# A change to a kernel

A Trainium2 kernel in raw Bass. Each change is traced through the code before it is run; then its result is given, and at the end why.

## The inputs

From the reference program:

~~~python
D_MODEL = 1024
BATCH = 1
SEQ = 256
DEPTH = 2
N_META = 16
LRU_WIDTH = D_MODEL
LRU_HEADS = 4
LRU_BLOCK = LRU_WIDTH // LRU_HEADS
LRU_C = 8.0
CONV_WIDTH = 4
GDN_HEADS = 8
GDN_HEAD_DIM = 128
GDN_WIDTH = GDN_HEADS * GDN_HEAD_DIM
GDN_CHUNK = 64
AB_SPLITS = (LRU_WIDTH, 2 * LRU_WIDTH, 2 * LRU_WIDTH + 3 * GDN_WIDTH,
             2 * LRU_WIDTH + 4 * GDN_WIDTH, 2 * LRU_WIDTH + 4 * GDN_WIDTH + GDN_HEADS)
AB_IN_COLS = 2 * LRU_WIDTH + 4 * GDN_WIDTH + 2 * GDN_HEADS
AB_MIX_WIDTH = LRU_WIDTH + GDN_WIDTH
S5_GROUP = 16
S5_STATE = 64
S5_GROUPS = D_MODEL // S5_GROUP
N_EXPERTS = 64
TOP_K = 8
N_GROUPS = 8
TOPK_GROUPS = 4
EXPERT_FF = 256
SHARED_FF = 256
ROUTED_SCALE = 2.5
ALPHA = (2.0 * DEPTH) ** 0.25
BETA = (8.0 * DEPTH) ** -0.25
N_EVEN = (DEPTH + 1) // 2
N_ODD = DEPTH // 2
LN_EPS = 1e-5
NORM_EPS = 1e-6
kernel_name = 'hybrid_rglru_gdn_s5_moe_deepnorm'
~~~

The reference program's inputs, by name, type and shape:

~~~text
x: float32 [1, 256, 1024]
meta_tokens: float32 [16, 1024]
ab_w_in: float32 [1, 1024, 6160]
ab_conv_w: float32 [1, 4, 1024]
ab_conv_b: float32 [1, 1024]
lru_w_r: float32 [1, 4, 256, 256]
lru_b_r: float32 [1, 1024]
lru_w_i: float32 [1, 4, 256, 256]
lru_b_i: float32 [1, 1024]
lru_lambda: float32 [1, 1024]
gdn_conv_w: float32 [1, 4, 3072]
gdn_a_log: float32 [1, 8]
gdn_dt_bias: float32 [1, 8]
gdn_norm_w: float32 [1, 128]
ab_w_out: float32 [1, 2048, 1024]
s5_lambda_re: float32 [1, 64, 64]
s5_lambda_im: float32 [1, 64, 64]
s5_log_dt: float32 [1, 64]
s5_b_re: float32 [1, 64, 64, 16]
s5_b_im: float32 [1, 64, 64, 16]
s5_c_re: float32 [1, 64, 16, 64]
s5_c_im: float32 [1, 64, 16, 64]
s5_d: float32 [1, 1024]
s5_w_out: float32 [1, 1024, 2048]
moe_w_router: float32 [2, 1024, 64]
moe_router_bias: float32 [2, 64]
moe_w_gate: float32 [2, 64, 1024, 256]
moe_w_up: float32 [2, 64, 1024, 256]
moe_w_down: float32 [2, 64, 256, 1024]
moe_shared_w_gate: float32 [2, 1024, 256]
moe_shared_w_up: float32 [2, 1024, 256]
moe_shared_w_down: float32 [2, 256, 1024]
ln_mix_g: float32 [2, 1024]
ln_mix_b: float32 [2, 1024]
ln_ffn_g: float32 [2, 1024]
ln_ffn_b: float32 [2, 1024]
~~~

## The kernel

This version passes the check below. Parts that the changes do not touch are left out, as marked.

~~~python
import math
from contextlib import ExitStack
import numpy as np
import concourse.bass as bass
from concourse import mybir
ALU = mybir.AluOpType
ACT = mybir.ActivationFunctionType
AX_X = mybir.AxisListType.X
F32 = mybir.dt.float32
I32 = mybir.dt.int32
U32 = mybir.dt.uint32
P = 128
# ... lines 13 to 15 left out
T = META + SEQ
DC = D // P
DEPTH = 2
# ... lines 19 to 27 left out
CHUNKS = ((0, META), (META, P), (META + P, P))
LEVELS = 6
HALF = P // 2
# ... lines 31 to 36 left out
E = 64
# ... lines 38 to 40 left out
AHEAD = 3
# ... lines 42 to 50 left out
WIDTHS = (2, 2, 4, 4) + 14 * (2,) + (4,) + 5 * (2,) + (4, 2, 4)
STARTS = [sum(WIDTHS[:i]) for i in range(len(WIDTHS))]
UNITS = [range(j, j + n) for j, n in zip(STARTS, WIDTHS)]
PAIR_RANKS = sum(n for n in WIDTHS if n == 2)
def first_rank(i):
    same = sum(n for n in WIDTHS[:i] if n == WIDTHS[i])
# ... lines 57 to 73 left out
def times_loaded(layer, j, among=range(E)):
    same = [n for n in among if SLOT_OF[n] == SLOT_OF[j]]
# ... lines 76 to 97 left out
        self.eng, self.sem, self.n = eng, sem, 0
# ... lines 99 to 102 left out
class Signals:
# ... lines 104 to 107 left out
    def __call__(self, name):
        self.held.append(self.nc.alloc_semaphore(self.prefix + name, num=self.numbers[len(self.held)]))
# ... lines 110 to 120 left out
    odd, even, both = free[:ODD_STAGE], free[ODD_STAGE:-EXCHANGE], free[-EXCHANGE:]
# ... lines 122 to 140 left out
        mm = pe.matmul(out, lru_w[:, g, m // 2, q, (m % 2) * P:(m % 2 + 1) * P], mem["xa"][:, 2 * (m // 2) + q, :],
                       start=(q == 0), stop=(q == 1))
# ... lines 143 to 145 left out
def in_projection(nc, k, ctx, mem):
# ... lines 147 to 154 left out
    with ExitStack() as inner:
        sem = inner.enter_context(Signals(nc, mem["numbers"]["odd"]))
        upper, low = mem["upper"], mem["route_consts"]
        ps, sums = mem["bank"][0:4], mem["bank"][4:6]
        sq = inner.enter_context(nc.sbuf_tensor("qk_squares", [P, 4, T], F32))
        root = inner.enter_context(nc.sbuf_tensor("qk_roots", [P, T], F32))
        small = inner.enter_context(nc.sbuf_tensor("decay_scratch", [BD_ROWS, 5, T], F32))
# ... lines 162 to 168 left out
        decayed, rows_out, rows_in = sem("decays_done"), sem("head_rows_stored"), sem("head_rows_spread")
        squared, summed, rooted, normed = sem("qk_squared"), sem("qk_summed"), sem("qk_rooted"), sem("qk_normed")
# ... lines 171 to 202 left out
        with nc.Block(no_gpsimd_drain=True) as block:
# ... lines 204 to 322 left out
            def _(act):
# ... lines 324 to 331 left out
                for n in range(N + 2):
# ... lines 333 to 335 left out
                    if n < N:
                        m, src = IN_ORDER[n], ps[place(n) % 4][:, 0:T]
                        act.wait_ge(proj_done, place(n) + 1)
                        if n in conv_at:
                            tap = CONV - 1
                            if m < 24:
                                act.activation(qkv[:, m, :], src, ACT.Identity,
                                               scale=conv_w[:, m, tap:tap + 1]).then_inc(started, 1)
                            else:
                                act.activation(xa[:, m - 32, :], src, ACT.Identity,
                                               scale=conv_w[:, m - 8, tap:tap + 1], bias=conv_b[:, m - 32:m - 31]).then_inc(started, 1)
# ... lines 347 to 358 left out
                    if n in (10, 18, 26, 34):
# ... lines 360 to 364 left out
                        act.activation(root[:], sums[g % 2][:, 0:T], ACT.Sqrt, scale=float(P) if q else 1.0,
                                       bias=eps[:, q:q + 1]).then_inc(rooted, 1)
# ... lines 367 to 401 left out
            def _(dve):
# ... lines 403 to 433 left out
                for cs, n in enumerate(conv_at):
# ... lines 435 to 454 left out
                    if n in norms_at:
                        g = norms_at.index(n)
                        dve.wait_ge(rows_in, norms_in[g])
                        normal = qkv[:, 4 * g:4 * g + 4, :]
                        dve.tensor_tensor(normal, normal, norms[g], ALU.mult).then_inc(normed, 1)
                    if n in (40, 44):
                        half = slice(n - 40, n - 36)
                        dve.wait_ge(normed, 2)
                        dve.wait_ge(rows_in, beta_in)
                        dve.tensor_tensor(kb_o[:, half], kb_o[:, half], keys[:, half], ALU.mult)
                dve.wait_ge(rows_in, decays_in)
def group_mixers(nc, k, ctx, mem):
    qkv, xa, y, ring = mem["qkv"], mem["xa"], mem["y"], mem["dense"]
    ident, ident2, offmask, causal = mem["ident"], mem["ident2"], mem["offmask"], mem["causal"]
    keys, queries, values = qkv[:, 0:8, :], qkv[:, 8:16, :], qkv[:, 16:24, :]
    gb, kb = mem["gb"], mem["kb_o"]
    JOIN, AHEAD = LEVELS, 6
    SETS = [(1, 0, 4), (1, 4, 4), (2, 0, 4), (2, 4, 4), (0, 0, 8)]
    with ExitStack() as inner:
        sem = inner.enter_context(Signals(nc, mem["numbers"]["even"]))
        sb = lambda name, shape: inner.enter_context(nc.sbuf_tensor(name, shape, F32))
        bank = mem["bank"]
# ... lines 477 to 496 left out
        S = flat_values[:, 0:HEADS * P].rearrange("p (h d) -> p h d", h=HEADS)
# ... lines 498 to 522 left out
        masked = [w for w in work if w[0] < LEVELS]
        width = lambda s: HALF if s < 4 else META
        heads = lambda s: SETS[s][2]
        halves = (slice(0, HALF), slice(HALF, P))
# ... lines 527 to 534 left out
        with nc.Block(no_gpsimd_drain=True) as block:
            @block.sync
            def _(sp):
# ... lines 538 to 548 left out
                for name in EXPERT_CONSTS:
                    sp.dma_start(mem[name][:], k[name]).then_inc(mem["expert_consts"], 16)
# ... lines 551 to 560 left out
            def _(pe):
# ... lines 562 to 573 left out
                for i in range(12):
                    cc, q, half = i // 4, i // 2 % 2, i % 2
                    t0, n = CHUNKS[cc]
# ... lines 577 to 582 left out
                for s, (cc, h0, nh) in enumerate(SETS):
                    t0, n = CHUNKS[cc]
# ... lines 585 to 644 left out
                def solve_rhs(i):
                    cc, half = rec[i]
                    t0, n = CHUNKS[cc]
# ... lines 648 to 656 left out
                def new_values(i):
                    cc, half = rec[i]
                    t0, n = CHUNKS[cc]
# ... lines 660 to 671 left out
                def outputs(i):
                    cc, half = rec[i]
                    t0, n = CHUNKS[cc]
# ... lines 675 to 779 left out
            def _(act):
                for i in range(16):
                    act.wait_ge(*((mem["gates_ahead"], i + 1) if i < GATES_AHEAD else (s_lg, i - GATES_AHEAD + 1)))
                    act.activation(gates[:, i, :], lru_gate_bank(mem, i), ACT.Tanh, scale=0.5,
                                   bias=mem["lru_b"][:, i:i + 1]).then_inc(s_gate, 1)
# ... lines 785 to 797 left out
                for c in range(DC):
                    act.wait_ge(s_u, c + 1)
                    act.activation(lru_t[:, c, :], gates[:, c, :], ACT.Tanh, scale=c8[:, c:c + 1],
                                   bias=c8[:, c:c + 1]).then_inc(s_th, 1)
                act.wait_ge(s_th, DC)
                for c in range(DC):
                    act.activation(gates[:, c, :], gates[:, c, :], ACT.Exp, scale=c8[:, c:c + 1],
                                   bias=c8[:, c:c + 1]).then_inc(s_th, 1)
                act.wait_ge(s_th, 2 * DC)
                act.wait_ge(s_kk, 2 * len(SETS))
                def values_in(i):
# ... lines 809 to 814 left out
                    act.copy(vn[0:n, half, :], bank[value_bank(i)][0:n, :]).then_inc(s_vnc, 1)
                def roots(i):
# ... lines 817 to 824 left out
                    act.activation(o_rt[0:n, cc, hs], o_sq[0:n, cc, hs], ACT.Sqrt, scale=1.0 / P,
                                   bias=mem["eps"][0:n, 0:1]).then_inc(s_rt, 1)
                def state_in(i):
                    act.wait_ge(s_s, i + 1)
                    act.copy(S[:, 4 * i:4 * i + 4, :], bank[6 + i][:].rearrange("p (h d) -> p h d", h=4)).then_inc(s_sc, 1)
                for i, (lv, s) in enumerate(work):
# ... lines 831 to 839 left out
                    act.copy(T1[rows, i % 2, cols], bank[i % 2][rows, cols]).then_inc(s_t1c, 1)
# ... lines 841 to 843 left out
                    if i % 3 == 0 and 0 < i <= 3 * DC:
                        c = i // 3 - 1
                        act.wait_ge(s_m, c + 1)
                        act.activation(lru_t[:, c, :], lru_t[:, c, :], ACT.Sqrt, scale=-0.25).then_inc(s_sqrt, 1)
# ... lines 848 to 890 left out
            def _(dve):
# ... lines 892 to 905 left out
                for s, (cc, h0, nh) in enumerate(SETS):
                    t0, n = CHUNKS[cc]
# ... lines 908 to 918 left out
                for i in range(12):
                    cc, q, half = i // 4, i // 2 % 2, i % 2
                    t0, n = CHUNKS[cc]
# ... lines 922 to 1022 left out
                def gate_rows(i):
                    cc, half = rec[i]
                    t0, n = CHUNKS[cc]
# ... lines 1026 to 1091 left out
EXPERT_CONSTS = ("sort_par", "unit_first", "spread_pos", "slot_id", "tok", "pair_base")
# ... lines 1093 to 1111 left out
def layer_norm(mem, sem, sb):
    hN, acc, ones, ln, eps = mem["hT"], mem["acc"], mem["ones"], mem["ln_par"], mem["eps"]
    sums, sqs = mem["bank"][0:2]
    sq, mean, rstd = sb("ln_sq", [P, DC, T]), sb("ln_mean", [P, T]), sb("ln_rstd", [P, T])
    meaned, centred, squared, sq_summed, logged, rooted, scaled, out = (sem(f"ln_{n}") for n in (
# ... lines 1117 to 1122 left out
    def scalar(act):
        for c in range(DC):
            act.wait_ge(centred, c + 1)
            act.activation(sq[:, c, :], hN[:, c, :], ACT.Square).then_inc(squared, 1)
        act.wait_ge(sq_summed, 1)
        act.activation(rstd[:], sqs[:, 0:T], ACT.Ln, scale=1.0 / D, bias=eps[:, 2:3]).then_inc(logged, 1)
        act.wait_ge(logged, 1)
        act.activation(rstd[:], rstd[:], ACT.Exp, scale=-0.5).then_inc(rooted, 1)
        for c in range(DC):
            gain, shift = (ln[:, (2 + i) * DC + c:(2 + i) * DC + c + 1] for i in range(2))
            act.wait_ge(scaled, c + 1)
            act.activation(hN[:, c, :], hN[:, c, :], ACT.Identity, scale=gain, bias=shift).then_inc(out, 1)
    def vector(dve):
        dve.tensor_scalar(mean[:], sums[:, 0:T], 1.0 / D, None, ALU.mult).then_inc(meaned, 1)
        dve.wait_ge(meaned, 1)
        for c in range(DC):
            dve.tensor_tensor(hN[:, c, :], acc[:, c, :], mean[:], ALU.subtract).then_inc(centred, 1)
        dve.wait_ge(rooted, 1)
        for c in range(DC):
            dve.tensor_tensor(hN[:, c, :], hN[:, c, :], rstd[:], ALU.mult).then_inc(scaled, 1)
# ... lines 1143 to 1145 left out
def expert_exchange(nc, mem, layer, held):
    W = T - first_token(layer)
    sem = held.enter_context(Signals(nc, mem["numbers"]["exchange"], f"x{layer}_", layer == DEPTH - 1))
    sb = lambda name, shape, dt=F32: held.enter_context(nc.sbuf_tensor(f"x{layer}_{name}", shape, dt))
    ex = {"xg": sb("xg", [P, 2, D]), "selw": sb("selw", [P, AHEAD, P]), "gsb": sb("gsb", [P, 2, W]), "hit": sb("hit", [P, W]),
          "sg": sb("sg", [P, 4, W]), "idf": sb("idf", [P, 1]), "idx": sb("idx", [P, 4, 1], I32)}
    for name in ("xg_zero", "going", "unit_selected", "rows_broadcast", "gates_in", "scatter_ready", "index_summed",
                 "index_ready"):
        ex[name] = sem(name)
# ... lines 1155 to 1158 left out
        mem["gate_up_5"] = sb("gate_up_5", [P, GATE_UP])
# ... lines 1160 to 1162 left out
def shared_half(pe, mem, ex, hN, bank, j, cs=range(DC)):
    q, m = divmod(j, FC)
    W, w_gu = hN.shape[-1], shared_weights(mem)[0]
    for c in cs:
        mm = pe.matmul(bank[:, 0:W], w_gu[:, c, q * FF + m * P:q * FF + (m + 1) * P], hN[:, c, :],
                       start=(c == 0), stop=(c == DC - 1))
    if cs[-1] == DC - 1:
        mm.then_inc(ex["sh_gu"], 1)
# ... lines 1171 to 1178 left out
def is_wide(i):
    return int(len(UNITS[i]) == 4)
def select_unit(dve, mem, ex, i, shift):
    dve.tensor_scalar(ex["selw"][:, i % AHEAD, :], mem["spread_pos"][:, is_wide(i), :], shift, None,
                      ALU.is_equal).then_inc(ex["unit_selected"], 1)
def spread_unit(pe, mem, ex, i, banks, W):
    pe.wait_ge(ex["unit_selected"], i + 1)
    selw, pg = ex["selw"][:, i % AHEAD, :], mem["pg"]
    pe.matmul(banks[0][:, 0:W], selw[0:E], pg[0:E, 0:W], start=True, stop=True)
    pe.matmul(banks[1][:, 0:W], selw[E:], pg[E:, 0:W], start=True, stop=True).then_inc(ex["rows_broadcast"], 1)
def gates_in(act, ex, i, banks, W):
    act.wait_ge(ex["rows_broadcast"], i + 1)
    if i >= 2:
        act.wait_ge(ex["scatter_ready"], i - 1)
    act.copy(ex["gsb"][:, i % 2], banks[1][:, 0:W]).then_inc(ex["gates_in"], 1)
def place_unit(dve, mem, ex, i, banks, W):
    scatter_unit(dve, mem, ex, i, banks, W)
    locate_unit(dve, mem, ex, i, banks, W)
def scatter_unit(dve, mem, ex, i, banks, W):
    dve.wait_ge(ex["gates_in"], i + 1)
    mine = mem["slot_id"][:, is_wide(i):is_wide(i) + 1]
    dve.scalar_tensor_tensor(out=ex["sg"][:, i % 4, :], in0=banks[0][:, 0:W], scalar=mine, in1=ex["gsb"][:, i % 2],
                             op0=ALU.is_equal, op1=ALU.mult).then_inc(ex["scatter_ready"], 1)
def locate_unit(dve, mem, ex, i, banks, W):
    dve.wait_ge(ex["rows_broadcast"], i + 1)
    mine = mem["slot_id"][:, is_wide(i):is_wide(i) + 1]
    if i > 0:
        dve.wait_ge(ex["index_ready"], i)
    dve.scalar_tensor_tensor(out=ex["hit"][:], in0=banks[0][:, 0:W], scalar=mine, in1=mem["tok"][:, 0:W],
                             op0=ALU.is_equal, op1=ALU.mult, accum_out=ex["idf"][:]).then_inc(ex["index_summed"], 1)
    dve.wait_ge(ex["index_summed"], i + 1)
    if i >= 4:
        dve.wait_ge(ex["gathered"][i % 2], 16 * ((i - 4) // 2 + 1))
    dve.tensor_scalar_add(ex["idx"][:, i % 4, :], ex["idf"][:], OUTSIDE).then_inc(ex["index_ready"], 1)
def gather(pool, mem, ex, i):
    pool.wait_ge(ex["index_ready"], i + 1)
    pool.sem_inc(ex["going"], 1)
    pool.indirect_dma_start(
        out=ex["xg"][:, i % 2, :], out_offset=None, in_=mem["rows_dram"],
        in_offset=bass.IndirectOffsetOnAxis(ap=ex["idx"][:, i % 4, :], axis=0),
        bounds_check=T - 1, oob_is_err=False).then_inc(ex["gathered"][i % 2], 16)
def norm_and_route(nc, k, mem, layer, ex):
    first, tiles = first_token(layer), token_tiles(layer)
    W, NT = T - first, len(tiles)
    hN, ident, pg, ones, ln, eps = mem["hT"][:, :, first:], mem["ident"], mem["pg"], mem["ones"], mem["ln_par"], mem["eps"]
    with ExitStack() as inner:
# ... lines 1225 to 1231 stand in the diff
        key_ps, sort_ps = bank[5], bank[3]
        sq, mean, rstd = mem["acc"][:, :, 0:W], sb("mean", [P, W]), sb("rstd", [P, W])
        rows = rows_of(mem["acc"], 2)
        tail = sb("rows_tail", [META, D]) if NT > 2 else None
        row_tile = lambda tt: rows[:, tt, :] if tt < 2 else tail[:]
# ... lines 1237 to 1244 stand in the diff
        m8 = sb("m8", [P, NT * GROUPS, 8])
        gs, g8, gm = (sb(n, [P, NT, GROUPS]) for n in ("gs", "g8", "gm"))
        t8, ws = sb("t8", [P, NT, 8]), sb("ws", [P, NT])
        maskT = sb("maskT", [E, W])
        cm, key, rank, extra = (sb(n, [E, 1]) for n in ("cm", "key", "rank", "extra"))
        keys, above, at_rank = (sb(n, [E, E]) for n in ("keys", "above", "at_rank"))
        row, rank2 = sb("row", [1, E]), sb("rank2", [P, 1])
        sort = mem["sort_par"]
        key_off, number, ranks, twice, extras = (sort[:, a:b] for a, b in (
            (0, 1), (1, 2), (2, 2 + E), (2 + E, 2 + E + P), (2 + E + P, 2 + 2 * E + P)))
        ahead, warm = halves_ahead(layer), sb("warm", [1, 1])
        loaded, gu_ready = mem["router_loaded"], mem["shared_gate_up_ready"]
        meaned, centred, squared, sq_summed, sd_ready, rooted, scaled, out = (sem(n) for n in (
            "meaned", "centred", "squared", "sq_summed", "deviation", "rooted", "scaled", "normed"))
        weighed, biased, bias_in, logits, logit_in, scored = (sem(n) for n in (
            "weights_scaled", "bias_summed", "bias_in", "logits_summed", "logits_scaled", "scored"))
        score_turned, rows_t, rows_c, stored = sem("scores_turned"), sem("rows_turned"), sem("rows_copied"), mem["rows_stored"]
        step_s, selected, gated, ranked, masked, placed = (sem(n) for n in (
            "step", "selected", "gated", "ranked", "mask_in", "placed"))
# ... lines 1264 to 1269 stand in the diff
            @block.sync
            def _(sp):
                load_shared_down(sp, k, mem, layer)
                sp.wait_ge(asked, layer + 1)
                sp.wait_ge(ordered, 1)
                load_expert(sp, k, mem, layer, FIXED)
            @block.gpsimd
            def _(pool):
                pool.memset(ex["xg"][:], 0.0).then_inc(ex["xg_zero"], 1)
# ... lines 1279 to 1284 stand in the diff
                pool.wait_ge(stored, 16 * sum(len(token_tiles(la)) for la in range(layer + 1)))
                pool.wait_ge(ex["xg_zero"], 1)
                for i in range(2):
                    gather(pool, mem, ex, i)
                    pool.sem_inc(asked, 1)
            @block.tensor
# ... lines 1291 to 1297 stand in the diff
                    mm = pe.matmul(sqs[:, 0:W], ones[:], sq[:, c, :], start=(c == 0), stop=(c == DC - 1))
# ... lines 1299 to 1313 stand in the diff
                    pe.wait_ge(out, 4 * half + 4)
                    if i == 3:
                        pe.wait_ge(bias_in, 1)
                    elif i >= 4:
                        pe.wait_ge(rows_c, i - 3)
                    for c in range(4):
                        mm = pe.transpose(row_ps[i][0:n, c * P:(c + 1) * P], hN[:, 4 * half + c, t0:t0 + n], ident[:])
                    mm.then_inc(rows_t, 1)
                for i in range(2 * NT):
# ... lines 1323 to 1360 stand in the diff
                    act.activation(sq[:, c, :], hN[:, c, :], ACT.Square).then_inc(squared, 1)
# ... lines 1362 to 1384 stand in the diff
            def _(dve):
                step = Chain(dve, step_s)
                link = step.done
                dve.tensor_scalar(mean[:], sums[:, 0:W], 1.0 / D, None, ALU.mult).then_inc(meaned, 1)
                dve.wait_ge(meaned, 1)
                for c in range(DC):
# ... lines 1391 to 1409 stand in the diff
                    ins = dve.max(out=m8[:, i, :], in_=bi[:, i // GROUPS, (i % GROUPS) * 8:(i % GROUPS + 1) * 8])
                link(ins)
                gsf = gs[:].rearrange("p t g -> p (t g)")
                link(dve.tensor_tensor(gsf, m8[:, :, 0], m8[:, :, 1], ALU.add))
                for tt in range(NT):
                    ins = dve.max(out=g8[:, tt, :], in_=gs[:, tt, :])
                link(ins)
                link(dve.memset(g8[:, :, TOP_GROUPS:], 3e30))
                for tt in range(NT):
                    ins = dve.match_replace(out=gm[:, tt, :], in_to_replace=g8[:, tt, :], in_values=gs[:, tt, :],
                                            imm_value=-3e30)
# ... lines 1421 to 1423 left out
                link(dve.scalar_tensor_tensor(out=flat(mb),
                                              in0=gm[:].rearrange("p t g -> p (t g)").unsqueeze(2).broadcast_to(
                                                  [P, NT * GROUPS, 8]),
                                              scalar=-2e30, in1=flat(bi), op0=ALU.mult, op1=ALU.add))
                for tt in range(NT):
                    ins = dve.max(out=t8[:, tt, :], in_=mb[:, tt, :])
                link(ins)
                for tt in range(NT):
                    ins = dve.match_replace(out=mr[:, tt, :], in_to_replace=t8[:, tt, :], in_values=mb[:, tt, :],
                                            imm_value=-3e30)
                link(ins)
                dve.tensor_tensor(sel, mr[:], mb[:], ALU.not_equal).then_inc(selected, 1)
                dve.wait_ge(selected, 1)
                link(dve.tensor_tensor(gt, sc, sel, ALU.mult))
                link(dve.tensor_reduce(ws[:], gt, AX_X, ALU.add))
# ... lines 1439 to 1463 stand in the diff
                for i in range(2):
                    scatter_unit(dve, mem, ex, i, spread_ps[i], W)
                link(dve.tensor_copy(rank2[:], sort_ps[:, 2 * E:2 * E + 1]))
                dve.tensor_scalar(mem["unit_shift"][:], mem["unit_first"][:, 0:len(UNITS)], rank2[:, 0:1], None, ALU.add)
                link(dve.tensor_tensor(row[:], sort_ps[0:1, E:2 * E], extras[0:1], ALU.add))
                link(dve.tensor_reduce(rank2[0:1], row[:], AX_X, ALU.max))
                dve.tensor_copy(mem["count"][:], rank2[0:1]).then_inc(maxed, 1)
                dve.wait_ge(ex["rows_broadcast"], 2)
                link(dve.scalar_tensor_tensor(out=pg[0:E, 0:W], in0=maskT[:], scalar=extra[:, 0:1], in1=pg[0:E, 0:W],
                                              op0=ALU.mult, op1=ALU.add))
                for m in range(ahead - FC):
                    shared_gate(dve, mem, ex, sh_ps, m, W)
def experts(nc, k, mem, layer, ex, out=None):
    acc, ident, pg = mem["acc"], mem["ident"], mem["pg"]
    shift, xg, sg = mem["unit_shift"], ex["xg"], ex["sg"]
    gate_in, idf_ok, gathered = ex["gates_in"], ex["index_summed"], ex["gathered"]
    first, last, N = first_token(layer), layer == DEPTH - 1, len(UNITS)
    W = T - first
    PIECES = 2 * FC if last else DC
    total, out_rows = rows_of(mem["acc"], 2), rows_of(mem["hT"], 2)
    with ExitStack() as inner:
        sem = inner.enter_context(Signals(nc, mem["numbers"]["even"], f"e{layer}_", layer == DEPTH - 1))
        sb = lambda name, shape, dt=F32: inner.enter_context(nc.sbuf_tensor(f"e{layer}_{name}", shape, dt))
        bank = mem["bank"]
        t0b, t1b, gub, atb, y0b, y1b = bank[:6]
        cb = bank[6:] + [y0b, y1b]
        xgT = sb("xgT", [P, 2, DC, P])
        sl, ac, aT, ys = sb("sl", [P, FF]), sb("ac", [P, FF]), sb("aT", [P, FC, P]), view(mem["route_consts"], 0, D)
        gu_ready, dn_ready = mem["gate_up_ready"], mem["down_ready"]
        sh_dn, sh_out = sem("sh_down"), sem("sh_out")
        hN, shared_act = mem["hT"][:, :, first:], mem["shared_act"][:, :, 0:W]
# ... lines 1495 to 1498 left out
        gu, sil, mul, at, ate = sem("gate_up"), sem("silu"), sem("gated_act"), sem("act_turned"), sem("act_in")
        dn, ye0, ye1, cmm, addd = sem("down"), sem("y_in_a"), sem("y_in_b"), sem("combined"), sem("added")
        summed = sem("columns_summed")
        sh_ps, ahead = (None, bank[7], y0b, y1b), halves_ahead(layer)
        spread_to = lambda i: (y0b, y1b) if i < AHEAD else (t0b, t1b)
        def piece(m):
            return slice(m % 2 * P, (m % 2 + 1) * P), m % 2, m // 2, slice(m // 2 * BLOCK, (m // 2 + 1) * BLOCK)
        rounds = more_rounds(k, mem, layer, sem, (addd, PIECES * N), PIECES, piece, dict(
            bank=bank, xg=xg, xgT=xgT, selw=ex["selw"], basew=ex["selw"][:, 1, :], gsb=ex["gsb"], hit=ex["hit"], sg=sg,
            idf=ex["idf"], idx=ex["idx"], sl=sl, ac=ac,
            aT=aT, ys=ys, gu_w=lambda e: gate_up_weights(mem, ROUND_SLOT + e), dn_w=lambda e: down_weights(mem, ROUND_SLOT + e)))
        parts = sb("row_sums", [P, 4]) if last else None
        final = final_norm(k, mem, sem, out, total, out_rows, parts, xg, xgT, addd, PIECES * N) if last else None
        with nc.Block(no_gpsimd_drain=not last) as block:
            @block.sync
            def _(sp):
                def experts_after(i):
                    js = [j for j in LOADS[i] if j != SHARED_NEXT]
                    es = [expert_at(sp, mem, j) for j in js]
                    if js[0] in IN_HALVES:
                        for half, freed in enumerate((gu_low, gu)):
# ... lines 1520 to 1560 left out
            def _(pe):
# ... lines 1562 to 1575 left out
                def gate_up(i, low_done=None):
                    n = P // len(UNITS[i])
                    for j in UNITS[i]:
                        if j in IN_HALVES:
                            pe.wait_ge(mem["gate_up_low_ready"][SLOT_OF[j]], times_loaded(layer, j, IN_HALVES))
                        else:
                            pe.wait_ge(gu_ready[SLOT_OF[j]], times_loaded(layer, j))
# ... lines 1583 to 1586 left out
                    for c in range(DC):
                        if c == DC // 2 and low_done is not None:
                            low_done()
                        for j in UNITS[i] if c == DC // 2 else ():
                            if j in IN_HALVES:
                                pe.wait_ge(gu_ready[SLOT_OF[j]], times_loaded(layer, j))
# ... lines 1593 to 1694 left out
            def _(act):
                def turned_in(i):
# ... lines 1697 to 1699 left out
                    act.copy(xgT[:, i % 2, 0:4, :], t0b[:].rearrange("p (c n) -> p c n", c=4)).then_inc(ev0, 1)
# ... lines 1701 to 1703 left out
                for i in range(N):
# ... lines 1705 to 1715 left out
                    act.copy(aT[:], atb[:, 0:FF].rearrange("p (f n) -> p f n", f=FC)).then_inc(ate, 1)
# ... lines 1717 to 1721 left out
                    act.copy(ys[:, 0:BLOCK], y0b[:]).then_inc(ye0, 1)
# ... lines 1723 to 1726 left out
            def _(dve):
                def select(i):
                    dve.wait_ge(ex["rows_broadcast"], i - AHEAD + 1)
# ... lines 1730 to 1802 left out
def final_norm(k, mem, sem, out, total, out_rows, parts, xg, xgT, addd, done):
    small = mem["unit_shift"]
    neg_mean, var, std, rstd = (small[:, 2 * i:2 * i + 2] for i in range(4))
    affine = mem["dense"][:].rearrange("p i c n -> p (i c n)")[:, 0:2 * D].rearrange("p (i d) -> p i d", i=2)
    centred_rows, squares = xg, xgT[:].rearrange("p i c n -> p i (c n)")
    table_held, affine_in, centre, spread, rooted, scaled, ready, stored = (sem(n) for n in (
# ... lines 1809 to 1821 left out
    def scalar(act):
        act.wait_ge(table_held, 1)
        for tile in range(2):
# ... lines 1825 to 1828 left out
            act.activation(std[:, tile:tile + 1], var[:, tile:tile + 1], ACT.Sqrt, scale=1.0 / D,
                           bias=mem["eps"][:, 2:3]).then_inc(rooted, 1)
    def vector(dve):
# ... lines 1832 to 1836 left out
        for tile in range(2):
            dve.wait_ge(centre, tile + 1)
            dve.scalar_tensor_tensor(out=centred_rows[:, tile, :], in0=total[:, tile, :], scalar=neg_mean[:, tile:tile + 1],
                                     in1=affine[:, 0, :], op0=ALU.add, op1=ALU.mult).then_inc(scaled, 1)
        for tile in range(2):
            dve.wait_ge(rooted, tile + 1)
            dve.reciprocal(rstd[:, tile:tile + 1], std[:, tile:tile + 1]).then_inc(scaled, 1)
            dve.wait_ge(scaled, 3 + tile)
# ... lines 1845 to 1850 left out
def more_rounds(k, mem, layer, sem, main, PIECES, piece, buf):
    acc, ident, pg, base, slot_id, tok = (mem[n] for n in ("acc", "ident", "pg", "pair_base", "slot_id", "tok"))
    bank, xg, xgT, selw, basew, gsb, hit, sg, idf, idx, sl, ac, aT, ys, gu_w, dn_w = (buf[n] for n in (
        "bank", "xg", "xgT", "selw", "basew", "gsb", "hit", "sg", "idf", "idx", "sl", "ac", "aT", "ys", "gu_w", "dn_w"))
    t0b, t1b, gub, atb, y0b, y1b, c0b, c1b = bank
    W, last = T - first_token(layer), layer == DEPTH - 1
    gu_ready, dn_ready, passed = sem("round_gate_up_ready"), sem("round_down_ready"), sem("round_passed")
    round_set, picked, rows_bc, gate_in, placed, indexed, going, gathered = (sem(f"round_{n}") for n in (
        "set", "picked", "rows_broadcast", "gates_in", "placed", "indexed", "gather_going", "gathered"))
    turned, in_a, in_b, gu, silu, mul, at, ate = (sem(f"round_{n}") for n in (
        "turned", "turned_in_a", "turned_in_b", "gate_up", "silu", "gated", "act_turned", "act_in"))
# ... lines 1862 to 1878 left out
    def sync(sp, longest):
        def item(p, n):
            for e in range(2):
                w_gate_up, w_down = expert_slot(mem, ROUND_SLOT + e)
                sp.dma_start(w_gate_up, k["moe_gate_up"][layer, p * 2 + e]).then_inc(gu_ready, 16)
# ... lines 1884 to 1894 left out
    def tensor(pe, longest, summed):
        def item(p, n):
            pe.wait_ge(picked, n)
            pe.matmul(t0b[:, 0:W], selw[0:E, 0, :], pg[0:E, 0:W], start=True, stop=True)
            pe.matmul(t1b[:, 0:W], selw[E:, 0, :], pg[E:, 0:W], start=True, stop=True).then_inc(rows_bc, 1)
# ... lines 1900 to 1907 left out
            pe.wait_ge(gu_ready, n * 32)
# ... lines 1909 to 1944 left out
    def scalar(act, longest, at_end=None):
        def item(p, n):
            act.wait_ge(rows_bc, n)
            act.copy(gsb[:, 0], t1b[:, 0:W]).then_inc(gate_in, 1)
            act.wait_ge(turned, n)
            act.copy(xgT[:, 0, 0:4, :], t0b[:].rearrange("p (c n) -> p c n", c=4)).then_inc(in_a, 1)
# ... lines 1951 to 1953 left out
            act.copy(aT[:], atb[:, 0:FF].rearrange("p (f n) -> p f n", f=FC)).then_inc(ate, 1)
            act.wait_ge(dn, n)
            act.copy(ys[:, 0:BLOCK], y0b[:]).then_inc(y_a, 1)
        over_items(act, longest, item, at_end=at_end)
    def vector(dve, longest, total, parts):
        def new_round(r):
            dve.tensor_scalar_add(pg[0:E, 0:W], pg[0:E, 0:W], -float(SLOTS)).then_inc(round_set, 1)
# ... lines 1961 to 1963 left out
        def item(p, n):
            dve.tensor_scalar(selw[:, 0, :], basew[:], 0.0, None, ALU.is_equal).then_inc(picked, 1)
            dve.wait_ge(gate_in, n)
            dve.tensor_scalar_add(basew[:], basew[:], -2.0).then_inc(placed, 1)
            dve.scalar_tensor_tensor(out=sg[:, 0, :], in0=t0b[:, 0:W], scalar=slot_id[:, 0:1], in1=gsb[:, 0],
                                     op0=ALU.is_equal, op1=ALU.mult).then_inc(placed, 1)
            dve.scalar_tensor_tensor(out=hit[:], in0=t0b[:, 0:W], scalar=slot_id[:, 0:1], in1=tok[:, 0:W],
                                     op0=ALU.is_equal, op1=ALU.mult, accum_out=idf[:]).then_inc(placed, 1)
            dve.wait_ge(placed, n * 3)
# ... lines 1973 to 2033 left out
def s5_sines(act, act_sem, phase_sem, mem):
# ... lines 2035 to 2041 left out
    act.activation(par[:, 6, :], par[:, 3, :], ACT.Sin, scale=0.5).then_inc(act_sem, 1)
# ... lines 2043 to 2202 left out
def s5_mixer(nc, k, mem, ex, buffers):
    hT, ring = mem["hT"], mem["dense"]
    with ExitStack() as outer:
        first = first_token(DEPTH - 1)
        W, FS = T - first, first // STEP
        hN = hT[:, :, first:]
# ... lines 2209 to 2355 left out
        with ExitStack() as inner:
            sem = glu
            mem["experts"] = ex.enter_context(nc.sbuf_tensor("experts1", [P, 4, 3 * D * FF // P], F32))
            ps, sums = mem["bank"][0:4], mem["bank"][4]
# ... lines 2360 to 2420 left out
def trunk(nc, k, out, phases=4):
    with ExitStack() as ctx:
        sb = lambda name, shape, dt=F32: ctx.enter_context(nc.sbuf_tensor(name, shape, dt))
        sem = lambda name: ctx.enter_context(nc.semaphore(name))
        mem = {
            "hT": sb("hT", [P, DC, T]), "dense": sb("dense_ring", [P, 2, DC, BLOCK]),
            "ident": sb("ident", [P, P]), "ones": sb("ones", [P, P]), "eps": sb("eps", [P, 3]),
            "ln_par": sb("ln_par", [P, 8 * DC]), "s5_d": sb("s5_d", [P, DC]),
            "s5_rho": sb("s5_rho", [P, S5_TILES]),
            "consts_loaded": sem("consts_loaded"), "rows_stored": sem("rows_stored"), "expert_consts": sem("expert_consts_loaded"),
# ... lines 2431 to 2459 left out
        with ExitStack() as mix:
            msb = lambda name, shape, dt=F32: mix.enter_context(nc.sbuf_tensor(name, shape, dt))
            mem |= {
# ... lines 2463 to 2470 left out
                "lru_w_ready": mix.enter_context(nc.semaphore("lru_w_ready")),
                "gates_ahead": mix.enter_context(nc.semaphore("lru_gates_ahead")),
# ... lines 2473 to 2479 left out
        ex = ctx.enter_context(ExitStack())
# ... lines 2481 to 2494 left out
def constants():
# ... lines 2496 to 2498 left out
    row, col = i[:, None] % HALF, np.arange(HALF)[None, :]
# ... lines 2500 to 2502 left out
    ex = np.arange(E)
# ... lines 2504 to 2510 left out
    return {
        "ident": np.eye(P, dtype=f), "ident2": np.tile(np.eye(HALF, dtype=f), (2, 1)), "offmask": offmask,
        "causal": np.where(i[None, :] >= i[:, None], 0.0, -1e4).astype(f),
        "eps": np.tile(np.array([[NORM_EPS, NORM_EPS * P, LN_EPS]], f), (P, 1)),
        "after": (t[None, None, :] > tile_tok[:, :, None]).astype(f),
# ... lines 2516 to 2518 left out
        "unit_first": np.concatenate([np.tile(-first, (P, 1)), i[:, None] % E - first[None, 0:2]], axis=1).astype(f),
# ... lines 2520 to 2549 left out
    for layer in range(DEPTH):
# ... lines 2551 to 2598 left out
~~~

## The check

Each version is built for the chip and then run in the instruction-level simulator with its race detector on. The run must end, and the outputs must be finite and agree with the reference within bounds. A version can fail by a data race, a semaphore race, a deadlock, NaN or inf, wrong values, a read of memory that it has not written, or a refusal by the build. The simulator fills memory that was never written with NaN and refuses most reads of bytes that still belong to an earlier tile. The race detector takes semaphore waits and drains, with what follows from them, as order. Queue order serves between TensorE's matmuls and transposes, except in the row-tile case below; on another engine it does not order a compute instruction's write after an earlier compute instruction's read, whatever the distance. It also counts as data races, when nothing orders them, two engines on one PSUM bank and 32-partition quadrant, reads included; two matmuls from different row tiles of one tiling mode into one bank and quadrant; and two Pool instructions in which different Q7 cores both read or both write the same 16 partitions, the cores being counted from each operand's start partition. A wait on an engine's compute instruction covers its earlier compute instructions. Most reads of SBUF or PSUM bytes last written under another tensor's name are refused, padding included.

## Change 1, to the kernel above

~~~diff
--- before.py
+++ after.py
@@ -1225,7 +1225,7 @@
         sem = inner.enter_context(Signals(nc, mem["numbers"]["odd"], f"r{layer}_"))
         sb = lambda name, shape, dt=F32: inner.enter_context(nc.sbuf_tensor(f"r{layer}_{name}", shape, dt))
         bank = mem["bank"]
-        sums, sqs, lg_ps, bias_ps, sc_ps, rank_ps, both_ps = (bank[b] for b in (4, 5, 6, 7, 0, 5, 3))
+        sums, sqs, lg_ps, bias_ps, sc_ps, rank_ps, mask_ps, gate_ps = (bank[b] for b in (4, 5, 6, 7, 0, 5, 3, 4))
         row_ps = [bank[b] for b in (1, 2, 3, 7, 1, 2)]
         sh_ps = [bank[b] for b in (6, 4, 5, 3)]
         spread_ps = ((bank[1], bank[2]), (bank[7], bank[0]))
@@ -1237,8 +1237,8 @@
         wr, rb, after = (mem[n] for n in ("router_w", "router_b", "after"))
         steady = after.rearrange("p a t -> p (a t)")[:, 0:2 * P]
         wg = sb("wg", [P, DC, E]) if layer == DEPTH - 1 else view(mem["gate_up_5"], 0, DC, E)
-        lgT = sb("logits", [E, W]) if layer == DEPTH - 1 else mem["gate_up_5"][0:E, DC * E:DC * E + W]
-        bias = sb("logit_bias", [E, 1])
+        lgT = sb("logits", [P, W]) if layer == DEPTH - 1 else mem["gate_up_5"][:, DC * E:DC * E + W]
+        bias, halves = sb("logit_bias", [1, E]), (slice(0, E), slice(E, 2 * E))
         bi, mb, mr = (sb(n, [P, NT, E]) for n in ("bi", "mb", "mr"))
         sg2 = sb("sel_gates", [P, NT, 2, E])
         sel, gt = sg2[:, :, 0, :], sg2[:, :, 1, :]
@@ -1264,6 +1264,7 @@
         keyed, spread, placed_by, sorted_, maxed = (sem(n) for n in (
             "keys_ready", "keys_spread", "ranks_ready", "sorted", "count_ready"))
         warmed, ordered, asked = sem("table_held"), sem("order_ready"), sem("gather_asked")
+        scaled_late, gates_spread = sem("scaled_on_pool"), sem("gates_spread")
         gain = lambda c: ln[:, 4 * layer * DC + c:4 * layer * DC + c + 1]
         shift = lambda c: ln[:, (4 * layer + 1) * DC + c:(4 * layer + 1) * DC + c + 1]
         with nc.Block(no_gpsimd_drain=True) as block:
@@ -1279,6 +1280,10 @@
                 pool.wait_ge(loaded, 48 * (layer + 1))
                 pool.tensor_tensor(wg[:], wr[:], ln[:, 4 * layer * DC:(4 * layer + 1) * DC].unsqueeze(2).broadcast_to(
                     [P, DC, E]), ALU.mult).then_inc(weighed, 1)
+                pool.wait_ge(rooted, 1)
+                pool.wait_ge(logits, DC)
+                for c in range(3, DC):
+                    pool.tensor_tensor(hN[:, c, :], hN[:, c, :], mean[:], ALU.mult).then_inc(scaled_late, 1)
                 for tt, (t0, n) in enumerate(tiles):
                     pool.wait_ge(rows_c, NT + tt + 1)
                     pool.dma_start(mem["rows_dram"][t0:t0 + n, :], row_tile(tt)[0:n]).then_inc(stored, 16)
@@ -1291,7 +1296,7 @@
             def _(pe):
                 pe.wait_ge(loaded, 48 * (layer + 1))
                 for c in range(DC):
-                    mm = pe.matmul(bias_ps[0:E, 0:1], wr[:, c, :], shift(c), start=(c == 0), stop=(c == DC - 1))
+                    mm = pe.matmul(bias_ps[0:1, 0:E], shift(c), wr[:, c, :], start=(c == 0), stop=(c == DC - 1))
                 mm.then_inc(biased, 1)
                 for c in range(DC):
                     pe.wait_ge(squared, c + 1)
@@ -1299,15 +1304,21 @@
                 mm.then_inc(sq_summed, 1)
                 pe.wait_ge(weighed, 1)
                 for c in range(DC):
-                    pe.matmul(lg_ps[0:E, 0:W], wg[:, c, :], hN[:, c, :], start=(c == 0), stop=(c == DC - 1)).then_inc(logits, 1)
+                    pe.matmul(lg_ps[halves[c % 2], 0:W], wg[:, c, :], hN[:, c, :], start=(c < 2),
+                              stop=(c == DC - 1)).then_inc(logits, 1)
+                pe.wait_ge(bias_in, 1)
+                pe.wait_ge(sd_ready, 1)
+                pe.matmul(lg_ps[halves[0], 0:W], bias[:], rstd[0:1, 0:W], start=False, stop=True).then_inc(logits, 1)
                 def stay_busy(n):
                     for _ in range(n):
                         pe.matmul(bank[4][:, 0:2 * P], ident[:], steady, start=True, stop=True)
-                stay_busy(2)
-                pe.wait_ge(scored, 1)
+                pe.wait_ge(logit_in, 1)
                 for tt, (t0, n) in enumerate(tiles):
-                    mm = pe.transpose(sc_ps[0:n, tt * E:(tt + 1) * E], lgT[:, t0:t0 + n], ident[0:E, 0:E])
+                    for q, block_of in enumerate(halves):
+                        mm = pe.matmul(sc_ps[0:n, tt * E:(tt + 1) * E], lgT[:, t0:t0 + n], ident[:, block_of],
+                                       start=(q == 0), stop=(q == 1))
                 mm.then_inc(score_turned, 1)
+                stay_busy(4)
                 def turn_rows(i):
                     half, tt = divmod(i, NT)
                     t0, n = tiles[tt]
@@ -1323,38 +1334,45 @@
                     if i == NT:
                         stay_busy(1)
                     turn_rows(i)
-                stay_busy(2)
+                pe.wait_ge(gu_ready, 16 * (layer + 1))
+                shared_half(pe, mem, ex, hN, sh_ps[0], 0, range(0, 2))
                 pe.wait_ge(selected, 1)
+                pe.wait_ge(rows_c, 3)
+                for tt, (t0, n) in enumerate(tiles):
+                    mm = pe.transpose(mask_ps[0:E, t0:t0 + n], sel[0:n, tt, :], ident[0:n, 0:n])
+                mm.then_inc(ranked, 1)
                 for tt, (t0, n) in enumerate(tiles):
                     mm = pe.matmul(rank_ps[0:E, t0:W], sel[0:n, tt, :], after[0:n, tt, t0:W],
                                    start=(tt == 0), stop=(tt == NT - 1))
                 mm.then_inc(ranked, 1)
+                pe.wait_ge(rows_c, 2 * NT)
+                pe.wait_ge(placed, 1)
+                for i in range(2):
+                    pe.wait_ge(ex["unit_selected"], i + 1)
+                    pe.matmul(spread_ps[i][0][:, 0:W], ex["selw"][0:E, i, :], pg[0:E, 0:W], start=True,
+                              stop=True).then_inc(ex["rows_broadcast"], 1)
                 pe.wait_ge(gated, 1)
-                pe.wait_ge(rows_c, 3)
                 for tt, (t0, n) in enumerate(tiles):
-                    mm = pe.transpose(both_ps[:, t0:t0 + n], sg2[0:n, tt].rearrange("p q e -> p (q e)"), ident[0:n, 0:n])
+                    mm = pe.matmul(gate_ps[E:, t0:t0 + n], gt[0:n, tt, :], ident[0:n, 0:n], start=True, stop=True)
                 mm.then_inc(ranked, 1)
-                stay_busy(2)
-                pe.wait_ge(placed, 2)
-                pe.wait_ge(rows_c, 2 * NT)
-                for i in range(2):
-                    spread_unit(pe, mem, ex, i, spread_ps[i], W)
+                shared_half(pe, mem, ex, hN, sh_ps[0], 0, range(2, 3))
                 pe.wait_ge(mem["expert_consts"], 16 * len(EXPERT_CONSTS))
                 pe.wait_ge(keyed, 1)
                 pe.matmul(key_ps[0:E, 0:E], ones[0:E, 0:E], keys[:], start=True, stop=True).then_inc(spread, 1)
-                stay_busy(1)
-                pe.wait_ge(masked, 1)
+                pe.wait_ge(masked, 2)
+                for i in range(2):
+                    pe.matmul(spread_ps[i][1][:, 0:W], ex["selw"][E:, i, :], pg[E:, 0:W], start=True,
+                              stop=True).then_inc(gates_spread, 1)
+                shared_half(pe, mem, ex, hN, sh_ps[0], 0, range(3, 4))
                 pe.wait_ge(placed_by, 2)
                 pe.matmul(sort_ps[:, 2 * E:2 * E + 1], twice, rank[:], start=True, stop=True)
                 pe.matmul(sort_ps[0:1, 0:E], number, at_rank[:], start=True, stop=True)
                 pe.matmul(sort_ps[0:1, E:2 * E], cm[:], at_rank[:], start=True, stop=True).then_inc(sorted_, 1)
-                pe.wait_ge(gu_ready, 16 * (layer + 1))
-                for j in range(ahead):
-                    shared_half(pe, mem, ex, hN, sh_ps[j], j)
+                shared_half(pe, mem, ex, hN, sh_ps[0], 0, range(4, DC))
             @block.scalar
             def _(act):
                 def normal(c):
-                    act.wait_ge(scaled, c + 1)
+                    act.wait_ge(*((scaled, c + 1) if c < 3 else (scaled_late, c - 2)))
                     act.activation(hN[:, c, :], hN[:, c, :], ACT.Identity, scale=gain(c), bias=shift(c)).then_inc(out, 1)
                 for c in range(DC):
                     act.wait_ge(centred, c + 1)
@@ -1362,23 +1380,23 @@
                 act.wait_ge(sq_summed, 1)
                 act.activation(rstd[:], sqs[:, 0:W], ACT.Sqrt, scale=1.0 / D, bias=eps[:, 2:3]).then_inc(sd_ready, 1)
                 act.activation(warm[:], eps[0:1, 0:1], ACT.Sigmoid).then_inc(warmed, 1)
-                for c in range(3):
-                    normal(c)
-                act.wait_ge(logit_in, 1)
-                act.wait_ge(bias_in, 1)
-                act.activation(lgT[:], lgT[:], ACT.Sigmoid, bias=bias[:, 0:1]).then_inc(scored, 1)
-                for c in range(3, DC):
+                normal(0)
+                act.wait_ge(score_turned, 1)
+                act.activation(sc_ps[:, 0:NT * E], sc_ps[:, 0:NT * E], ACT.Sigmoid).then_inc(scored, 1)
+                for c in range(1, DC):
                     normal(c)
                 for i in range(2 * NT):
                     half, tt = divmod(i, NT)
                     n = tiles[tt][1]
                     act.wait_ge(rows_t, i + 1)
                     act.copy(row_tile(tt)[0:n, half * BLOCK:(half + 1) * BLOCK], row_ps[i][0:n, :]).then_inc(rows_c, 1)
-                act.wait_ge(ranked, 2)
-                act.copy(maskT[:], both_ps[0:E, 0:W]).then_inc(masked, 1)
-                act.copy(pg[E:, 0:W], both_ps[E:, 0:W]).then_inc(placed, 1)
+                act.wait_ge(ranked, 1)
+                act.copy(maskT[:], mask_ps[0:E, 0:W]).then_inc(masked, 1)
+                act.wait_ge(ranked, 3)
+                act.copy(pg[E:, 0:W], gate_ps[E:, 0:W]).then_inc(masked, 1)
                 for i in range(2):
-                    gates_in(act, ex, i, spread_ps[i], W)
+                    act.wait_ge(gates_spread, i + 1)
+                    act.copy(ex["gsb"][:, i], spread_ps[i][1][:, 0:W]).then_inc(ex["gates_in"], 1)
                 for m in range(min(ahead, FC)):
                     shared_silu(act, mem, ex, sh_ps, m, W)
             @block.vector
@@ -1391,19 +1409,22 @@
                     dve.tensor_tensor(hN[:, c, :], hN[:, c, :], mean[:], ALU.subtract).then_inc(centred, 1)
                 def scale(c):
                     dve.wait_ge(logits, c + 1)
-                    dve.tensor_tensor(hN[:, c, :], hN[:, c, :], rstd[:], ALU.mult).then_inc(scaled, 1)
+                    dve.tensor_tensor(hN[:, c, :], hN[:, c, :], mean[:], ALU.mult).then_inc(scaled, 1)
                 dve.wait_ge(biased, 1)
-                dve.tensor_copy(bias[:], bias_ps[0:E, 0:1]).then_inc(bias_in, 1)
+                dve.tensor_copy(bias[:], bias_ps[0:1, 0:E]).then_inc(bias_in, 1)
+                dve.wait_ge(mem["expert_consts"], 16 * len(EXPERT_CONSTS))
+                fixed = mem["unit_first"]
+                for i in range(2):
+                    select_unit(dve, mem, ex, i, fixed[:, len(UNITS) + i:len(UNITS) + i + 1])
+                dve.wait_ge(centred, DC)
                 dve.wait_ge(sd_ready, 1)
-                dve.reciprocal(rstd[:], rstd[:]).then_inc(rooted, 1)
+                dve.reciprocal(mean[:], rstd[:]).then_inc(rooted, 1)
                 dve.wait_ge(rooted, 1)
-                for c in range(0, 4):
+                dve.wait_ge(logits, DC + 1)
+                dve.tensor_tensor(lgT[:], lg_ps[:, 0:W], mean[:], ALU.mult).then_inc(logit_in, 1)
+                for c in range(3):
                     scale(c)
-                dve.wait_ge(logits, DC)
-                dve.tensor_tensor(lgT[:], lg_ps[0:E, 0:W], rstd[0:E], ALU.mult).then_inc(logit_in, 1)
-                for c in range(4, DC):
-                    scale(c)
-                dve.wait_ge(score_turned, 1)
+                dve.wait_ge(scored, 1)
                 sc = sc_ps[:, 0:NT * E].rearrange("p (t e) -> p t e", t=NT)
                 link(dve.tensor_tensor(bi[:], sc, rb[:].unsqueeze(1).broadcast_to([P, NT, E]), ALU.add))
                 for i in range(NT * GROUPS):
@@ -1439,25 +1460,22 @@
                 link(dve.reciprocal(ws[:], ws[:]))
                 link(dve.tensor_scalar(ws[:], ws[:], SCALE, None, ALU.mult))
                 dve.tensor_tensor(gt, gt, ws[:].unsqueeze(2).broadcast_to([P, NT, E]), ALU.mult).then_inc(gated, 1)
-                dve.wait_ge(mem["expert_consts"], 16 * len(EXPERT_CONSTS))
-                fixed = mem["unit_first"]
-                for i in range(2):
-                    select_unit(dve, mem, ex, i, fixed[:, len(UNITS) + i:len(UNITS) + i + 1])
+                dve.wait_ge(ranked, 2)
                 dve.wait_ge(masked, 1)
                 dve.scalar_tensor_tensor(out=pg[0:E, 0:W], in0=rank_ps[0:E, 0:W], scalar=1.0, in1=maskT[:],
                                          op0=ALU.add, op1=ALU.mult).then_inc(placed, 1)
-                dve.wait_ge(placed, 2)
+                dve.wait_ge(placed, 1)
                 link(dve.tensor_reduce(cm[:], pg[0:E, 0:W], AX_X, ALU.max))
+                locate_unit(dve, mem, ex, 0, spread_ps[0], W)
                 link(dve.scalar_tensor_tensor(out=key[:], in0=cm[:], scalar=float(E), in1=key_off, op0=ALU.mult,
                                               op1=ALU.add))
                 dve.tensor_scalar(keys[:], ident[0:E, 0:E], key[:, 0:1], None, ALU.mult).then_inc(keyed, 1)
-                locate_unit(dve, mem, ex, 0, spread_ps[0], W)
+                locate_unit(dve, mem, ex, 1, spread_ps[1], W)
                 dve.wait_ge(spread, 1)
                 dve.scalar_tensor_tensor(out=above[:], in0=key_ps[0:E, 0:E], scalar=key[:, 0:1], in1=ones[0:E, 0:E],
                                          op0=ALU.is_gt, op1=ALU.mult, accum_out=rank[:]).then_inc(placed_by, 1)
                 dve.wait_ge(placed_by, 1)
                 dve.tensor_scalar(at_rank[:], ranks, rank[:, 0:1], None, ALU.is_equal).then_inc(placed_by, 1)
-                locate_unit(dve, mem, ex, 1, spread_ps[1], W)
                 link(dve.tensor_scalar(extra[:], rank[:], PAIR_RANKS - 0.5, float(SLOTS // 2), ALU.is_gt, ALU.mult))
                 dve.wait_ge(sorted_, 1)
                 dve.tensor_copy(mem["order"][:], sort_ps[0:1, 0:E]).then_inc(ordered, 1)
~~~

### Trace

1. Hunks in order.
 - Names: `both_ps` becomes `mask_ps` (bank 3) and `gate_ps` (bank 4).
 - `lgT` grows from E to P partitions. `bias` becomes `[1, E]`.
 - New semaphores `scaled_late` and `gates_spread`.
 - Pool scales hN chunks 3..7.
 - PE: bias row, logits in two partition halves of bank 6, a bias matmul, a summing turn into bank 0, `shared_half` in pieces, mask and gate turned apart, the spread split in two.
 - ACT: sigmoid in place on bank 0, two `masked` copies, gsb copies.
 - DVE: reciprocal into `mean`, selects early, locates moved.

2. Logits. `start=(c < 2)`: c=0 starts partitions 0-63 of bank 6 and c=1 starts 64-127. The Trainium skill's page on PSUM says `first_mm` clears only the quadrants written, so c=1 leaves the sum of c=0 alone. c=2, 4, 6 add to the low half and 3, 5, 7 to the high half. The bias matmul (K=1, `bias[:]` by `rstd[0:1, 0:W]`) adds bias times deviation to the low half with `start=False`; `logits` reaches 9. Multiplying by `mean` = 1/deviation restores the bias exactly once. Does `rstd` still hold the deviation? `dve.reciprocal(mean[:], rstd[:])` no longer overwrites it. The algebra holds.

3. Bias path. `bias_ps[0:1, 0:E]` = shift.T @ wr has M=1, N=64. DVE copies it, `bias_in` = 1, and PE waits on it. Row piece 3 into bank 7 also keeps its `bias_in` wait.

4. Is `mean` overwritten while the subtractions still read it? `dve.wait_ge(centred, DC)` is put in front. Its new readers are DVE after `rooted` 1 and Pool after `pool.wait_ge(rooted, 1)`. Nothing writes it later.

5. Pool writes hN 3..7. Earlier readers are the ACT squares (before `sd_ready`, hence before `rooted`) and the PE logits (`logits` 8). DVE scales only 0..2. ACT `normal(3)` waits `scaled_late` 1 and `normal(7)` waits 5, matching five increments. All operands are SBUF and start on the same partition, so each Q7 core keeps its own 16.

6. Sum and turn. `lgT` is `[128, W]`. For each tile, q=0 uses `ident[:, 0:64]` to give the low half transposed and q=1 adds the high half; M=n, N=64. The start of the next tile clears bits but keeps the finished columns' data. `lgT` as a view occupies columns 512..784 of `gate_up_5`, beside `wg`, which already used all P partitions.

7. Sigmoid covers `sc_ps[:, 0:NT*E]`. In layer 0 the 16-token tile leaves partitions 16..127 of its 64 columns unwritten by the turn. Before the change, DVE's `bi` addition read the same bytes; now ACT first reads them and writes sigmoid values there. Later matmuls take only `0:n`. The bytes are under the bank's own name, and the previous version already read them without a refusal. DVE waits `scored`, PE does not touch bank 0 until `masked` 2, and that follows `gated`, DVE's last need of `sc`.

8. Does ACT's order lock? `normal(0)` needs `scaled` 1, which follows `logit_in`; PE meanwhile turns on `logit_in` alone. ACT then gets `score_turned`. DVE finishes scales 0..2 before waiting `scored`. There is no cycle.

9. Mask and ranks. Bank 3 last held row piece 2, and `rows_c` 3 guards it. `ranked` goes 1 (mask), 2 (rank), 3 (gate), all from PE. ACT's `masked` goes 1, 2. DVE waits `ranked` 2 and `masked` 1 and writes pg[0:E], giving `placed` 1. PE then spreads banks 1 and 7, after `rows_c` 2·NT. `gated` comes earlier in DVE's stream than `placed`, so PE's later wait on it cannot lock.

10. Gate. M=64 at partitions 64..127 of bank 4. The last busy matmul there is earlier on PE. `sums` was read before `logit_in`. ACT reads after `ranked` 3, and no printed PE write to bank 4 follows in this block. Here each tile's columns are written by one matmul with `start=True, stop=True`, so these disjoint columns need no accumulation.

11. Second half of the spread. The matmul into banks 2 and 0 waits `masked` 2, so pg[E:] is in. ACT waits `gates_spread` 1 and 2, copies, and `gates_in` reaches 2. With i below 2 no slot of gsb is reused. DVE locates read banks 1 and 7 while PE writes 6, 5, 2, 0, 3: no shared bank. The final pg[0:E] update waits `rows_broadcast` 2, covering both low matmuls.

12. selw is now selected early. Its constants are covered by the moved `expert_consts` wait. Does `rows_broadcast` still guard selw[E:] for the next select? Scatters 0 and 1 wait `gates_in`, which follows `gates_spread`, and DVE runs them before this block ends.

13. Sort. `key_ps` in bank 5 waits `keyed`, after DVE's rank read. `sort_ps` in bank 3 waits `placed_by` 2, and `masked` covered ACT's mask read. `locate_unit(1)` rewrites `hit` after `index_ready` 1. `extra` still has its `rank` through `placed_by` 1.

14. shared_half. Chunks 0..1, 2, 3, 4..7 go to bank 6, start at c=0, stop at c=7, one `sh_gu`. DVE's read of bank 6 ended at `logit_in`, and hN is complete by `out` 8. The removed loop was `for j in range(ahead)`; now only j=0 runs, while ACT keeps `range(min(ahead, FC))`. If `ahead` were 2 or more in a layer, the silu for m=1 would likely lack its half. `halves_ahead` is left out. In the passing code, j=3 would write bank 3 beside DVE's unordered `sort_ps` read, which rules out 4. The tuple `(None, bank[7], y0b, y1b)` gives `experts` banks for halves 1..3, which fits 1. The printed lines leave this open.

15. Space and numbers. `bias` grows about 252 bytes per partition. Printed router signals rise from 31 to 33 against `ODD_STAGE`, whose value is left out.

16. Weighing. No printed line shows a race, a stale read or wrong arithmetic. The riskiest new access is Pool's write of hN 3..7, closed by `pool.wait_ge(logits, DC)` with `rooted`. The residual risks are the dropped j loop (a hang) and the two extra semaphore numbers. The forecast is a pass.

Verdict before the run: it passes the check (chance of passing: 70 in 100).

### Result

The version passed the check. It also gave the right result on a Trainium2 chip.

## Why change 1 passed

A near version failed with a data race:

~~~text
PsumBankConflict: PSUM bank conflict (core 0): PE WRITE(banks) and the earlier PE WRITE(banks) both use PSUM bank 0, partitions 0-31, and nothing orders them: the earlier instruction is PE instruction #1430 and engine PE is only synchronized with PE instructions through #1429. PSUM collision: two Tensor Engine matmuls from different row tiles (stationary operands at SBUF partitions 0 and 64, tiling mode 64x128) write the same PSUM bank quadrant (partitions 0-127 and 0-127) without ordering. The PE array runs different row tiles of one tiling mode concurrently; on trn2 this is NRT error 1004 (PSUM_COLLISION) at 4 or more fp32 columns per matmul and silently wrong sums at 1-2 columns.
[cut]
~~~

From that version to this one:

~~~diff
--- before.py
+++ after.py
@@ -1315,6 +1315,6 @@
                 pe.wait_ge(logit_in, 1)
                 for tt, (t0, n) in enumerate(tiles):
-                    for q, rows_in in enumerate(halves):
-                        mm = pe.matmul(sc_ps[0:n, tt * E:(tt + 1) * E], lgT[rows_in, t0:t0 + n], ident[rows_in, rows_in],
+                    for q, block_of in enumerate(halves):
+                        mm = pe.matmul(sc_ps[0:n, tt * E:(tt + 1) * E], lgT[:, t0:t0 + n], ident[:, block_of],
                                        start=(q == 0), stop=(q == 1))
                 mm.then_inc(score_turned, 1)
~~~

The fragile place is the turn of the split logits into bank 0. The low and high halves of `lgT` must be added in `sc_ps`. The near version contracted them apart, with `lgT[rows_in, t0:t0 + n]` and `ident[rows_in, rows_in]`. Its stationary operands therefore started at partitions 0 and 64, two row tiles of mode 64x128, and both wrote the same bank and quadrants. The message names exactly that pair of PE writes. It says that row tiles of one mode run concurrently, and the skill's PSUM page says the same hazard raises error 1004 or gives silently wrong sums.

This version passes the whole `lgT[:, t0:t0 + n]` with `ident[:, block_of]`. Both matmuls contract 128 partitions from partition 0, so no second row tile exists and queue order serves. The zero rows of the identity block drop the other half: q=0 yields the low half and q=1 adds the high one.

The half-height matmuls of the spread keep apart by bank. `ex["selw"][0:E, i, :]` goes to banks 1 and 7, and `ex["selw"][E:, i, :]` to banks 2 and 0. The logit halves differ in column tile only, with full contraction.

The trace in hindsight. No step reached the deciding risk. Step 6 gave the operands and the sum correctly, but never asked which row tiles write bank 0. Step 16 calls Pool's write of hN 3..7 the "riskiest new access"; that write is closed by `rooted` and `logits`, while the row tiles in bank 0 went unnamed. Step 11's list "PE writes 6, 5, 2, 0, 3" is short: PE can also write bank 4 (gates), and bank 7 during locate 0. Still none is a bank being read. Recounts hold: 31 to 33 signals, 252 bytes, columns 512..784. Steps 14 and 15 rested on left-out `halves_ahead` and `ODD_STAGE`; the pass shows that neither the shortened j loop nor the two added semaphores breaks the run.

To carry over. When matmuls that accumulate or write into one PSUM bank and quadrant take partition slices of their operands, check the start partition of each stationary operand. Slices at 0 and 64 of one tiling mode are different row tiles that queue order does not separate, while full 128-partition operands with zero rows in the identity block are one tile.
